# A change to a kernel

A Trainium2 kernel in Tile for eight cores. Each change is traced through the code before it is run; then its result is given, and at the end why.

## The inputs

From the reference program:

~~~python
D_MODEL = 1024
BATCH = 1
SEQ = 512
DEPTH = 1
GRID_W = 64
CTX_LEN = 256
D_A = D_MODEL
HEAD_A = 64
H_A = D_A // HEAD_A
R_W = 64
R_A = 64
R_G = 128
SHIFT_W = 3
GN_EPS = 64e-5
D_B = D_MODEL
CHUNK = 128
G_B = 8
C_B = D_B // G_B
N_EXP = 16
CAP_FACTOR = 2
D_FF = 2 * D_MODEL
N_RWKV = 3 * D_A + 2 * R_W + 2 * R_A + R_G
N_IN = N_RWKV + 2 * D_B + 2 * D_MODEL
ALPHA = (2 * DEPTH) ** 0.25
BETA = (8 * DEPTH) ** -0.25
LN_EPS = 1e-5
kernel_name = "hybrid_rwkv7_gmlp_ecmoe_diffusion_block"
_first_inputs = setup_float32
_narrow_inputs = setup_float32
~~~

The reference program's inputs, by name, type and shape, before any split over the cores:

~~~text
x: bfloat16 [1, 512, 1024]
c: bfloat16 [1, 1024]
ctx: bfloat16 [1, 256, 1024]
c_ctx: bfloat16 [1024]
ada_w: bfloat16 [1, 1024, 6144]
ada_b: bfloat16 [1, 6144]
w_in: bfloat16 [1, 1024, 7552]
shift_conv: bfloat16 [1, 3, 3456]
w0: bfloat16 [1, 2, 1024]
w2: bfloat16 [1, 2, 64, 1024]
a0: bfloat16 [1, 2, 1024]
a2: bfloat16 [1, 2, 64, 1024]
g2: bfloat16 [1, 128, 1024]
k_k: bfloat16 [1, 1024]
k_a: bfloat16 [1, 1024]
r_k: bfloat16 [1, 16, 64]
lnx_g: bfloat16 [1, 1024]
lnx_b: bfloat16 [1, 1024]
sgu_ln_g: bfloat16 [1, 1024]
sgu_ln_b: bfloat16 [1, 1024]
sgu_w: bfloat16 [1, 8, 128, 128]
sgu_b: bfloat16 [1, 8, 128]
w_branch_a: bfloat16 [1, 1024, 1024]
w_branch_b: bfloat16 [1, 1024, 1024]
w_out: bfloat16 [1, 1024, 1024]
ln1_g: bfloat16 [1, 1024]
ln1_b: bfloat16 [1, 1024]
router_w: bfloat16 [1, 1024, 16]
exp_w1: bfloat16 [1, 16, 1024, 2048]
exp_w3: bfloat16 [1, 16, 1024, 2048]
exp_w2: bfloat16 [1, 16, 2048, 1024]
ln2_g: bfloat16 [1, 1024]
ln2_b: bfloat16 [1, 1024]
~~~

## The kernel

This version passes the check below. Parts that the changes do not touch are left out, as marked.

~~~python
import math
import ml_dtypes
import numpy as np
import concourse.bass as bass
import concourse.tile as tile
from concourse import mybir
BF = mybir.dt.bfloat16
F32 = mybir.dt.float32
AF = mybir.ActivationFunctionType
OP = mybir.AluOpType
AX = mybir.AxisListType
ALL8 = ("core_a", "core_b", "hbm")
GROUPS = [list(range(8))]
C0 = math.exp(-0.5)
ALPHA = 2.0 ** 0.25
LN_EPS = 1e-5
GN_EPS = 64e-5
def input_shard_spec():
    last3 = (None, None, ALL8)
    last2 = (None, ALL8)
    return {
        "ada_w": last3,
# ... lines 23 to 61 left out
    hs = np.zeros((128, 64))
# ... lines 63 to 74 left out
def kernel(tc, ins, outs):
    nc = tc.nc
    V, S, G, T = nc.vector, nc.scalar, nc.gpsimd, nc.tensor
# ... lines 78 to 82 left out
    with tc.tile_pool(name="pers", bufs=1) as pers, \
         tc.tile_pool(name="ringA", bufs=4) as ringA, \
         tc.tile_pool(name="ps", bufs=8, space=bass.MemoryType.PSUM) as psp:
        def after(a, b):
            tc.add_manual_dep(a.ins, b.ins.name, mybir.DependencyInfo(mybir.DependencyClass.Sync, mybir.DependencyReason.DATA))
        def behind(a, b):
            tc.add_manual_dep(a.ins, b.ins.name, mybir.DependencyInfo(mybir.DependencyClass.NoSync, mybir.DependencyReason.SCHED_ONLY))
        def ps(shape, dt=F32):
            return psp.tile(shape, dt, tag="b", name="psb")
        cb = pers.tile([128, tb.shape[1]], BF, name="cb")
        cf = pers.tile([128, 576], F32, name="cf")
        ident = cb[:, 0:128]
# ... lines 95 to 97 left out
        identd = cb[:, 896:960]
# ... lines 99 to 102 left out
        identf = cf[:, 0:128]
# ... lines 104 to 106 left out
        negh = pers.tile([128, 8], F32, name="negh")
        G.memset(negh[:], -0.5)
        flip = [0]
        def evict(dst, src):
            flip[0] ^= 1
            if flip[0]:
                S.copy(dst, src)
            else:
                V.tensor_copy(dst, src)
        epsc = pers.tile([128, 2], F32, name="epsc")
# ... lines 117 to 119 left out
        def rsq(out, in_, eps):
            k = 0 if eps == LN_EPS else 1
            li = S.activation(out, in_, AF.Ln, bias=epsc[:, k:k + 1])
            behind(li, expset[-1])
            ei = S.activation(out, out, AF.Exp, scale=-0.5)
            behind(ei, expset[-1])
            return ei
        def rsqrt(out, in_, n, p=128):
            G.tensor_tensor(out, in_, negh[0:p, 0:n], OP.pow)
        def warm(t, n):
            if n:
                T.matmul(t[:, 0:n], ident, cb[:, 256:256 + n], start=True, stop=True, skip_group_check=True)
        def keep_warm(n, rhs=None, prev=None):
            t = ps([128, 512])
            for _ in range(n):
                rr = cb[:, 256:768] if rhs is None else rhs
                m = T.matmul(t[:, 0:rr.shape[1]], ident, rr, start=True, stop=True, skip_group_check=True)
                if prev is not None:
                    behind(m, prev)
# ... lines 139 to 147 left out
        NSLOT = 9
        wtile = []
        wdma = []
        def wload(pool, n):
            for _ in range(n):
                src = wsrc[len(wtile)]
                kn = src.shape[1]
                wt = pool.tile([128, kn, 4096 // kn], BF, tag="w", name="wt")
                wtile.append(wt)
                for j in range(4):
                    ks = slice(kn // 4 * j, kn // 4 * j + kn // 4)
                    di = nc.sync.dma_start(out=wt[:, ks, :], in_=src[:, ks, :])
                    if len(wdma) >= 4:
                        after(di, wdma[-4])
                    wdma.append(di)
        ringB_cm = tc.tile_pool(name="ringB", bufs=4, side="right")
        ringD_cm = tc.tile_pool(name="ringD", bufs=2, side="right")
        def tok_T(src3, pool, nm):
            pT = ps([128, 8, 64], BF)
            for r in range(8):
                T.transpose(pT[:, r, :], src3(r), ident[0:64, 0:64])
            sT = pool.tile([128, 8, 64], BF, name=nm)
            V.tensor_copy(sT[:], pT[:])
            return sT
        def wmm(sT, wj):
            pp = ps([128, 512])
            for r in range(8):
                for h in range(2):
                    T.matmul(pp[64 * h:64 * h + 64, :], sT[:, r, :], wbt[2 * wj + r // 4][:, r % 4, 512 * h:512 * h + 512],
                             start=(r == 0), stop=(r == 7), skip_group_check=True)
            return pp
        with tc.tile_pool(name="st", bufs=1) as st:
            crow = st.tile([16, 128], BF, name="crow")
# ... lines 181 to 183 left out
            mid_cm = tc.tile_pool(name="mid", bufs=1)
            mid = mid_cm.__enter__()
            early_cm = tc.tile_pool(name="early", bufs=1, side="right")
            early = early_cm.__enter__()
            hT = early.tile([128, 8, 768], BF, name="hT")
            win2 = early.tile([128, 8, 512], BF, name="win2")
            xt = early.tile([128, 6, 1024], BF, tag="xt", name="xt")
# ... lines 191 to 196 left out
            adab = st.tile([2, 768], BF, name="adab")
            nc.sync.dma_start(out=adab[:], in_=ins["ada_b"].broadcast_to([2, 768]))
            ada = early.tile([128, 8, 768], BF, tag="ada", name="ada")
# ... lines 200 to 203 left out
            win = early.tile([128, 8, 768], BF, name="win")
            nc.sync.dma_start(out=win[:, :, 384:768], in_=win_d[:, :, 3072:3456])
            rows = st.tile([32, 128], BF, name="rows")
            G.memset(rows[:], 0.0)
            csil = st.tile([16, 128], F32, name="csil")
            S.activation(csil[:], crow[:], AF.Sigmoid)
            crs = st.tile([16, 128], BF, name="crs")
            V.tensor_tensor(crs[:], csil[:], crow[:], OP.mult)
            stt = st.tile([128, 6, 2, 6], F32, name="stt")
            mv = st.tile([128, 6, 2], F32, name="mv")
            ve = st.tile([128, 6], F32, name="ve")
            rs = st.tile([128, 6], F32, name="rs")
# ... lines 216 to 225 left out
            cs = st.tile([128, 2, 8], BF, name="cs")
# ... lines 227 to 233 left out
            modsb = st.tile([2, 768], BF, name="modsb")
            V.tensor_tensor(modsb[:, 0:512], pm0[:], adab[:, 0:512], OP.add)
            modi = V.tensor_tensor(modsb[:, 512:768], pm1[:], adab[:, 512:768], OP.add)
            modall = early.tile([2, 8, 768], BF, name="modall")
            mb = pers.tile([128, 4, 512], BF, name="mb")
            sel2 = st.tile([2, 64], BF, name="sel2")
# ... lines 240 to 242 left out
            def htrans(k):
                pt = ps([128, 768], BF)
                for i in (4, 5, 0, 1, 2, 3):
                    T.transpose(pt[:, 128 * i:128 * i + 128], xt[:, i, 128 * k:128 * k + 128], ident)
                pts.append(pt)
            def hevict(k):
                pt = pts[k]
                if k in (0, 2, 5):
                    S.activation(hT[:, k, 0:512], pt[:, 0:512], AF.Identity, bias=mcol[:, k, 0:1], scale=mcol[:, 8 + k, 0:1])
                    S.activation(hT[:, k, 512:768], pt[:, 512:768], AF.Identity, bias=mcol[:, k, 1:2], scale=mcol[:, 8 + k, 1:2])
                else:
                    V.tensor_scalar(hT[:, k, 0:512], pt[:, 0:512], mcol[:, 8 + k, 0:1], mcol[:, k, 0:1], OP.mult, OP.add)
                    V.tensor_scalar(hT[:, k, 512:768], pt[:, 512:768], mcol[:, 8 + k, 1:2], mcol[:, k, 1:2], OP.mult, OP.add)
            for k in range(5):
                htrans(k)
            with tc.collective(replica_groups=GROUPS, shared_outs=[modall[:]], sems=1) as cc:
                inc = cc.remote_dma_broadcast_einops(modall[:], modsb[:], remote_sem=cc.sems[0], repeat="R p f -> S p R f")
                cc.wait_inc(cc.sems[0], inc, acquire=[modall[:]])
            modf = modall[:].rearrange("p r f -> p (r f)")
            keep_warm(20, cb[:, 0:256])
# ... lines 263 to 265 left out
            mcol = st.tile([128, 16, 2], F32, name="mcol")
# ... lines 267 to 283 left out
            w2s = st.tile([128, 128], BF, name="w2s")
            nc.sync.dma_start(out=w2s[:], in_=ins["w2"][0].rearrange("d r c -> (d r) c"))
            a2s = st.tile([128, 128], BF, name="a2s")
# ... lines 287 to 292 left out
            g2s = st.tile([128, 128], BF, name="g2s")
            nc.sync.dma_start(out=g2s[:], in_=ins["g2"][0])
            sguw = st.tile([128, 128], BF, name="sguw")
            nc.sync.dma_start(out=sguw[:], in_=ins["sgu_w"][0, 0])
            bvec = st.tile([128, 4, 128], BF, name="bvec")
# ... lines 298 to 304 left out
            def wbload(n):
                for _ in range(n):
                    src = wbsrc[len(wbt)]
                    wt = ringA.tile([128, 4, 1024], BF, tag="w", name="wb")
                    wbt.append(wt)
                    for j in range(2):
                        nc.sync.dma_start(out=wt[:, 2 * j:2 * j + 2, :], in_=src[:, 2 * j:2 * j + 2, :])
# ... lines 312 to 316 left out
            zp = early.tile([128, 6, 772], BF, name="zp")
            for c0 in (0, 513, 514, 771):
                G.memset(zp[:, :, c0:c0 + 1], 0.0)
            kS = st.tile([128, 768], BF, name="kS")
            vS = st.tile([128, 768], BF, name="vS")
            rS = st.tile([128, 512], BF, name="rS")
            dwT = early.tile([128, 768], BF, tag="dwT", name="dwT")
            daT = early.tile([128, 768], BF, tag="daT", name="daT")
            dgT = st.tile([128, 512], BF, name="dgT")
            XC = ((0, 512), (512, 768))
            sg, aa, lastsig = [], [], []
            def projA(c):
                px = ps([128, 512])
                for k in range(8):
                    T.matmul(px[:], win[:, k, 128 * c:128 * c + 128], hT[:, k, 0:512], start=(k == 0), stop=(k == 7))
                S.copy(zp[:, c, 1:513], px[:])
                if c in (0, 5):
                    return
                pcx = ps([128, 256])
                for k in range(8):
                    T.matmul(pcx[:], win[:, k, 128 * c:128 * c + 128], hT[:, k, 512:768], start=(k == 0), stop=(k == 7))
                V.tensor_copy(zp[:, c, 515:771], pcx[:])
            def projB(c, put):
                for lo, hi in XC if c not in (0, 5) else XC[:1]:
                    sx = ps([128, hi - lo])
                    o = 0 if lo == 0 else 514
                    for j in range(3):
                        T.matmul(sx[:], diag[:, 3 * c + j, :], zp[:, c, o + j:o + j + hi - lo], start=(j == 0), stop=(j == 2))
                    put(lo, hi, sx)
            def shiftG(c, dst, tmp):
                for lo, hi in XC if c not in (0, 5) else XC[:1]:
                    o = 0 if lo == 0 else 514
                    n = hi - lo
                    G.tensor_scalar(dst[:, lo:hi], zp[:, c, o:o + n], col[:, 3 * c:3 * c + 1], None, OP.mult)
                    for j in (1, 2):
                        G.tensor_scalar(tmp[:, lo:hi], zp[:, c, o + j:o + j + n], col[:, 3 * c + j:3 * c + j + 1], None, OP.mult)
                        G.tensor_tensor(dst[:, lo:hi], dst[:, lo:hi], tmp[:, lo:hi], OP.add)
            def decay(d):
                sgt = early.tile([128, 768], F32, name=f"sg{d}")
                at = early.tile([128, 768], BF, name=f"aa{d}")
                for lo, hi in XC:
                    pw = ps([128, hi - lo])
                    T.matmul(pw[:], w2s[64 * d:64 * d + 64, :], dwT[64 * d:64 * d + 64, lo:hi], start=True, stop=True)
                    S.activation(sgt[:, lo:hi], pw[:], AF.Sigmoid, bias=col[:, 18 + d:19 + d])
                    pa = ps([128, hi - lo])
                    T.matmul(pa[:], a2s[64 * d:64 * d + 64, :], daT[64 * d:64 * d + 64, lo:hi], start=True, stop=True)
                    lastsig.append(S.activation(at[:, lo:hi], pa[:], AF.Sigmoid, bias=col[:, 20 + d:21 + d]))
                sg.append(sgt)
                aa.append(at)
            def modrows():
                for j in range(4):
                    pr = ps([128, 512])
                    for h in range(2):
                        T.matmul(pr[64 * h:64 * h + 64, :], sel2[:], modf[:, 2048 + 1024 * j + 512 * h:2560 + 1024 * j + 512 * h], start=True, stop=True)
                    V.tensor_scalar(mb[:, j, :], pr[:], 1.0 if j == 2 else 0.0, None, OP.add)
            vput = lambda dst: (lambda lo, hi, sx: V.tensor_copy(dst[:, lo:hi], sx[:]))
            projA(3)
            prow = ps([128, 32], BF)
            T.transpose(prow[:], rows[:], ident[0:32, 0:32])
            col = st.tile([128, 32], F32, name="col")
            V.tensor_copy(col[:], prow[:])
            omka = st.tile([128, 1], F32, name="omka")
            V.tensor_scalar(omka[:], col[:, 23:24], -1.0, 1.0, OP.mult, OP.add)
            diag = early.tile([128, 18, 128], BF, name="diag")
            for j in (9, 10, 11, 12, 13, 14, 3, 4, 5, 0, 1, 2, 15, 16, 17):
                (V if j in (9, 10, 11, 12, 13, 14, 3, 4, 5) else G).tensor_scalar(diag[:, j, :], ident, col[:, j:j + 1], None, OP.mult)
            projA(4)
            modrows()
# ... lines 385 to 392 left out
            for d in range(2):
                tms.append(early.tile([128, 768], BF, tag=("dwT", "daT")[d], name=f"tms{d}"))
                G.tensor_scalar(tms[d][:], aa[d][:], col[:, 23:24], omka[:], OP.mult, OP.add)
                G.tensor_tensor(tms[d][:], tms[d][:], kS[:], OP.mult)
            tF = early.tile([128, 4, 768], F32, tag="ada", name="tF")
            tB = early.tile([128, 8, 768], BF, tag="xt", name="tB")
# ... lines 399 to 419 left out
            xsrc = st.tile([128, 4, 384], BF, name="xsrc")
            uv = st.tile([128, 4, 256], F32, name="uv")
            ef = st.tile([128, 4, 256], BF, name="ef")
            vst = st.tile([128, 4, 6], F32, name="vst")
            vmv = st.tile([128, 4, 2], F32, name="vmv")
            projB(5, lambda lo, hi, sx: S.copy(dgT[:, lo:hi], sx[:]))
            for i in range(4):
                pz = ps([128, 512])
                for k in range(8):
                    T.matmul(pz[:], hT[:, k, 128 * i:128 * i + 128], win2[:, k, :], start=(k == 0), stop=(k == 7))
                S.copy(ef[:, i, :], pz[:, 0:256])
                S.copy(xsrc[:, i, 0:256], pz[:, 256:512])
            cmask = mid.tile([128, 768], BF, name="cmask")
            G.memset(cmask[:], 1.0)
            G.memset(cmask[:].rearrange("p (n t) -> p n t", t=64)[:, :, 0:1], 0.0)
            rk = mid.tile([128, 512], BF, name="rk")
            PC = mid.tile([128, 2, 12], F32, name="PC")
            KR, BT, KT, Z, Bt, Kt = [], [], [], [], [], []
            ch3 = lambda t: t.rearrange("p (n t) -> p n t", t=64)
            for d in range(2):
                cum = tF[:, 0, :]
                ex = tF[:, 1, :]
                V.tensor_tensor_scan(cum[:], cmask[:], sg[d][:], 0.0, OP.mult, OP.add)
                pci = S.activation(PC[:, d, :], ch3(cum[:])[:, :, 63], AF.Exp, scale=-C0)
                behind(pci, pre)
                if d == 0:
                    V.tensor_tensor(ex[:], cum[:], sg[d][:], OP.subtract)
                    inn, exx = cum, ex
                else:
                    V.tensor_tensor(ch3(ex[:]), ch3(cum[:])[:, :, 63:64].to_broadcast([128, 12, 64]), ch3(cum[:]), OP.subtract)
                    inn = tF[:, 2, :]
                    V.tensor_tensor(inn[:], ex[:], sg[d][:], OP.add)
# ... lines 452 to 458 left out
                if d == 0:
                    er = mid.tile([128, 512], BF, name="er_")
                    behind(S.activation(er[:], inn[:, 0:512], AF.Exp, scale=-C0), pre)
                else:
                    er = e1
                kr = mid.tile([128, 2, 768], BF, name=f"kr{d}")
                bt = mid.tile([128, 768], BF, name=f"bt{d}")
                kt = mid.tile([128, 768], BF, name=f"kt{d}")
# ... lines 467 to 469 left out
                V.tensor_tensor(kr[:, 1, 0:512], rS[:], er[:, 0:512], OP.mult)
                (G if d else V).tensor_tensor(tm[:], kk[:], aa[d][:], OP.mult)
                V.tensor_tensor(bt[:], tm[:], e2[:], OP.mult)
                if d == 0:
                    V.scalar_tensor_tensor(rk[:], tm2[:, 0:512], col[:, 24:25], rS[:], OP.mult, OP.mult)
                V.tensor_tensor(kt[:], tm2[:], e2[:], OP.mult)
                KR.append(kr); BT.append(bt); KT.append(kt)
            early_cm.__exit__(None, None, None)
            rw_cm = tc.tile_pool(name="rw", bufs=1, reuse_waits="tile")
            rw = rw_cm.__enter__()
            ringB = ringB_cm.__enter__()
            wload(ringB, 4)
            HP = (slice(0, 64), slice(64, 128))
            AT = [rw.tile([128, 2, 6, 4, 64], BF, name=f"AT{d}") for d in range(2)]
            inv_cm = tc.tile_pool(name="inv", bufs=1, side="right", reuse_waits="tile")
            inv = inv_cm.__enter__()
            AA = inv.tile([128, 2, 2, 6, 64], BF, name="AA")
            XT = rw.tile([128, 2, 2, 6, 64], BF, name="XT")
            XX = inv.tile([128, 2, 2, 6, 64], BF, name="XX")
            GTs = [inv.tile([128, 2, 2, 6, 64], BF, name=f"GT{q}") for q in range(4)]
            def gzero(q):
                b = 2 << q
                for d in range(2):
                    gv = GTs[q][:, d].rearrange("p h i (n w b) -> p (h i n) w b", w=2, b=b)[:, :, d, :]
                    S.activation(gv, cb[:, 0:384].rearrange("p (x b) -> p x b", b=b), AF.Copy, scale=0.0)
            gzero(0)
            bc6 = lambda m: m.unsqueeze(1).to_broadcast([128, 6, 64])
            def psw_(n=0):
                t = ps([128, 512])
                warm(t[:], n)
                return t
            def couple(d, h, src, a0):
                hp = HP[h]
                pA = psw_(256 if a0 == 0 else 0)
                pv4 = pA[:].rearrange("p (i a t) -> p i a t", i=4, a=2)
                for i in range(4):
                    for c in range(2):
                        tk = slice(128 * i + 64 * c, 128 * i + 64 * c + 64)
                        T.matmul(pv4[HP[c], i, :, :], src[d][hp, tk], KR[d][hp, :, tk], start=True, stop=True, skip_group_check=True)
                dst = AT[d][:, h, 0:4, a0:a0 + 2, :].rearrange("p i a t -> p i (a t)")
                msk = mk[d][:, 64 * a0:64 * a0 + 128].unsqueeze(1).to_broadcast([128, 4, 128])
                pv3 = pv4.rearrange("p i a t -> p i (a t)")
                if a0 == 0:
                    V.tensor_tensor(dst, pv3, msk, OP.mult)
                else:
                    S.copy(dst, pv3)
                    G.tensor_tensor(dst, dst, msk, OP.mult)
                pC = psw_()
                pc3 = pC[:, 0:128].rearrange("p (i t) -> p i t", i=2)
                for ii in range(2):
                    for c in range(2):
                        tk = slice(512 + 128 * ii + 64 * c, 512 + 128 * ii + 64 * c + 64)
                        T.matmul(pc3[HP[c], ii, :], src[d][hp, tk], KR[d][hp, 0, tk], start=True, stop=True, skip_group_check=True)
                V.tensor_tensor(AT[d][:, h, 4:6, a0, :], pc3, msk[:, 0:2, 0:64], OP.mult)
            for d in range(2):
                for h in range(2):
                    hp = HP[h]
                    pA = psw_(256)
                    pa3 = pA[:, 0:384].rearrange("p (i t) -> p i t", i=6)
                    for i in range(6):
                        for c in range(2):
                            tk = slice(128 * i + 64 * c, 128 * i + 64 * c + 64)
                            T.matmul(pa3[HP[c], i, :], KR[d][hp, 0, tk], BT[d][hp, tk], start=True, stop=True, skip_group_check=True)
                    V.tensor_tensor(AA[:, d, h, :, :], pa3, bc6(mkT[d]), OP.mult)
                    G.tensor_tensor(XX[:, d, h, :, :], AA[:, d, h, :, :], bc6(pairm), OP.mult)
                for h in range(2):
                    G.tensor_tensor(XX[:, d, h, :, :], XX[:, d, h, :, :], bc6(identd), OP.add)
                for h in range(2):
                    couple(d, h, BT, 0)
                    V.tensor_tensor(XT[:, d, h, :, :], AT[d][:, h, :, 0, :], bc6(identd), OP.add)
            for d in range(2):
                for h in range(2):
                    couple(d, h, KT, 2)
            for q in range(1, 4):
                gzero(q)
            vtok = mid.tile([128, 6, 128], BF, name="vtok")
            jobs = []
            def tokmajor(src, dst):
                pt = ps([128, 6, 128], BF)
                for i in range(6):
                    T.transpose(pt[:, i, :], src[:, 128 * i:128 * i + 128], ident)
                S.copy(dst, pt[:])
            for d in range(2):
                Z.append(mid.tile([128, 6, 256], BF, name=f"z{d}"))
                Bt.append(mid.tile([128, 6, 128], BF, name=f"btk{d}"))
                Kt.append(mid.tile([128, 6, 128], BF, name=f"ktk{d}"))
            jobs.append((vS[:], vtok[:]))
            for d in range(2):
                jobs.append((KR[d][:, 0, :], Z[d][:, :, 0:128]))
            for d in range(2):
                jobs.append((BT[d][:], Bt[d][:]))
            for d in range(2):
                jobs.append((KT[d][:], Kt[d][:]))
            acts = [S.activation(dgT[:], dgT[:], AF.Sigmoid)]
            acts.append(S.activation(uv[:], ef[:], AF.Erf, scale=1.0 / math.sqrt(2.0)))
            acts.append(S.activation(xsrc[:, :, 0:256], xsrc[:, :, 0:256], AF.Sigmoid))
            for a in acts:
                behind(a, lastexp)
                behind(a, e1i)
            for lv in range(5):
                GT = GTs[lv % 4]
                bsz = 2 << lv
                nb = 32 // bsz
                def half(ap, w):
                    if len(ap.shape) == 2:
                        return ap.rearrange("p (n w b) -> p n w b", w=2, b=bsz)[:, :, w, :]
                    return ap.rearrange("p i (n w b) -> p i n w b", w=2, b=bsz)[:, :, :, w, :]
                blk = lambda ap: ap.rearrange("p i (n b) -> p i n b", b=bsz)
                for d in range(2):
                    for h in range(2):
                        pg_ = ps([128, 6, 32])
                        for i in range(6):
                            for q in HP:
                                T.matmul(pg_[q, i, :], AA[q, d, h, i, :], half(XT[q, d, h, i, :], 1 - d), start=True, stop=True)
                        V.tensor_tensor(half(GT[:, d, h, :, :], 1 - d), blk(pg_[:]),
                                        half(lvm(d, lv), 1 - d).unsqueeze(1).to_broadcast([128, 6, nb, bsz]), OP.mult)
                        if h == 1 and jobs:
                            tokmajor(*jobs.pop(0))
                for d in range(2):
                    for h in range(2):
                        px_ = ps([128, 6, 32])
                        for i in range(6):
                            for q in HP:
                                T.matmul(px_[q, i, :], XX[q, d, h, i, :], half(GT[q, d, h, i, :], 1 - d), start=True, stop=True, skip_group_check=True)
                        V.tensor_tensor(half(XT[:, d, h, :, :], 1 - d), half(XT[:, d, h, :, :], 1 - d), blk(px_[:]), OP.add)
                        if lv < 4:
                            py_ = ps([128, 6, 32])
                            for i in range(6):
                                for q in HP:
                                    T.matmul(py_[q, i, :], GT[q, d, h, i, :], half(XX[q, d, h, i, :], d), start=True, stop=True, skip_group_check=True)
                            V.tensor_tensor(half(XX[:, d, h, :, :], d), half(XX[:, d, h, :, :], d), blk(py_[:]), OP.add)
                if lv == 1:
                    for i in range(4):
                        V.scalar_tensor_tensor(uv[:, i, :], uv[:, i, :], 1.0, ef[:, i, :], OP.add, OP.mult)
                        V.bn_stats(vst[:, i, :], uv[:, i, 128:256])
                        V.bn_aggr(vmv[:, i, :], vst[:, i, :])
                    vsq = st.tile([128, 4], F32, name="vsq")
                    vstat = st.tile([128, 4, 2], F32, name="vstat")
                    V.tensor_tensor(vsq[:], vmv[:, :, 0], vmv[:, :, 0], OP.mult)
                    V.tensor_tensor(vstat[:, :, 1], vmv[:, :, 1], vsq[:], OP.add)
                    V.tensor_copy(vstat[:, :, 0], vmv[:, :, 0])
                    pvs = ps([8, 128])
                    T.transpose(pvs[:], vstat[:].rearrange("p a b -> p (a b)"), identf)
                    vsT = st.tile([8, 128], F32, name="vsT")
                    V.tensor_copy(vsT[:], pvs[:])
                    vsall = st.tile([8, 8, 128], F32, name="vsall")
                    with tc.collective(replica_groups=GROUPS, shared_outs=[vsall[:]], sems=1) as cc:
                        inc = cc.remote_dma_broadcast_einops(vsall[:], vsT[:], remote_sem=cc.sems[0], repeat="R p f -> S p R f")
                        cc.wait_inc(cc.sems[0], inc, acquire=[vsall[:]])
                    for w in (4, 2, 1):
                        G.tensor_tensor(vsall[:, 0:w, :], vsall[:, 0:w, :], vsall[:, w:2 * w, :], OP.add)
                if lv == 0:
                    for d in range(2):
                        for i0, n in ((0, 4), (4, 2)):
                            pA = ps([128, 4, 128])
                            for i in range(n):
                                for h in range(2):
                                    for q in HP:
                                        T.matmul(pA[q, i, 64 * h:64 * h + 64], AT[d][q, h, i0 + i, 2, :],
                                                 vtok[q, i0 + i, 64 * h:64 * h + 64], start=True, stop=True)
                            S.copy(Z[d][:, i0:i0 + n, 128:256], pA[:, 0:n, :])
            inv_cm.__exit__(None, None, None)
            ringD = ringD_cm.__enter__()
            wload(ringD, 2)
            for d in range(2):
                for i2 in range(3):
                    pz = ps([128, 2, 2, 128])
                    zv = Z[d][:, 2 * i2:2 * i2 + 2, :].rearrange("p i (a b) -> p i a b", a=2)
                    for i in range(2):
                        for h in range(2):
                            hs = slice(64 * h, 64 * h + 64)
                            for q in HP:
                                T.matmul(pz[q, i, :, hs], XT[q, d, h, 2 * i2 + i, :], zv[q, i, :, hs], start=True, stop=True)
                    evict(zv, pz[:])
            psw = ps([128, 128], BF)
            T.transpose(psw[:], sguw[:], ident)
            sguT = st.tile([128, 128], BF, name="sguT")
            V.tensor_scalar(sguT[:], psw[:], 0.5, None, OP.mult)
            hsb = st.tile([128, 1], F32, name="hsb")
            V.tensor_scalar(hsb[:], col[:, 25:26], 0.5, None, OP.mult)
            pvg = ps([128, 4, 2])
            T.transpose(pvg[:].rearrange("p a b -> p (a b)"), vsall[:, 0, :], identf[0:8, 0:8])
            vg = st.tile([128, 4, 2], F32, name="vg")
            V.tensor_scalar(vg[:], pvg[:], 0.125, None, OP.mult)
            vm2 = st.tile([128, 4], F32, name="vm2")
            V.tensor_tensor(vm2[:], vg[:, :, 0], vg[:, :, 0], OP.mult)
            V.tensor_tensor(vm2[:], vg[:, :, 1], vm2[:], OP.subtract)
            V.tensor_scalar(vm2[:], vm2[:], 0.0, 4.0 * LN_EPS, OP.max, OP.add)
            vrs = st.tile([128, 4], F32, name="vrs")
            rsqrt(vrs[:], vm2[:], 4)
            vnb = st.tile([128, 4], F32, name="vnb")
            V.scalar_tensor_tensor(vnb[:], vg[:, :, 0], -1.0, vrs[:], OP.mult, OP.mult)
            Md = rw.tile([128, 2, 2, 6, 64], BF, name="Md")
            for d in range(2):
                for c in range(2):
                    q = HP[c]
                    pM = ps([128, 6, 64])
                    for i in range(6):
                        for h in range(2):
                            hs = HP[h]
                            T.matmul(pM[hs, i, :], Z[d][q, i, hs], Bt[d][q, i, hs], start=True, stop=True)
                    evict(Md[:, d, c, :, :], pM[:])
            Q = rw.tile([128, 2, 4, 2, 64], BF, name="Q")
            for d in range(2):
                for c in range(2):
                    q = HP[c]
                    pQ = ps([128, 4, 64])
                    for i in range(4):
                        for h in range(2):
                            T.matmul(pQ[HP[h], i, :], Z[d][q, i, HP[h]], AT[d][q, h, i, 1, :], start=True, stop=True)
                    if c == 0:
                        V.tensor_tensor(Q[:, d, :, c, :], pQ[:], KR[d][:, 1, 0:512].rearrange("p (a c b) -> p a c b", a=4, c=2)[:, :, c, :], OP.add)
                    else:
                        S.copy(Q[:, d, :, c, :], pQ[:])
                        G.tensor_tensor(Q[:, d, :, c, :], Q[:, d, :, c, :], KR[d][:, 1, 0:512].rearrange("p (a c b) -> p a c b", a=4, c=2)[:, :, c, :], OP.add)
            vn = st.tile([128, 4, 128], BF, name="vn")
            for i in range(4):
                S.activation(uv[:, i, 128:256], uv[:, i, 128:256], AF.Identity, bias=vnb[:, i:i + 1], scale=vrs[:, i:i + 1])
            G.tensor_tensor(uv[:, :, 128:256], uv[:, :, 128:256], bvec[:, 2:3, :].to_broadcast([128, 4, 128]), OP.mult)
            vni = G.tensor_tensor(vn[:], uv[:, :, 128:256], bvec[:, 3:4, :].to_broadcast([128, 4, 128]), OP.add)
            pb = ps([128, 4, 2])
            for i in range(4):
                T.matmul(pb[:, i, :], rk[:, 128 * i:128 * i + 128], hones, start=True, stop=True)
            bon = rw.tile([128, 8], F32, name="bon")
            S.copy(bon[:], pb[:].rearrange("p a b -> p (a b)"))
            pg = ps([128, 4, 128])
            for i in range(4):
                T.matmul(pg[:, i, :], dgT[:, 128 * i:128 * i + 128], g2s[:], start=True, stop=True)
            pgs = rw.tile([128, 4, 128], F32, name="pgs")
            S.copy(pgs[:], pg[:])
            bv = rw.tile([128, 8, 64], F32, name="bv")
            gp = rw.tile([128, 4, 128], F32, name="gp")
            bvf = bv[:].rearrange("p (a h) v -> p a (h v)", h=2)
            G.tensor_tensor(bv[:], vtok[:, 0:4, :].rearrange("p a (h v) -> p (a h) v", h=2), bon[:].unsqueeze(2).to_broadcast([128, 8, 64]), OP.mult)
            G.tensor_tensor(bvf, bvf, bvec[:, 1:2, :].to_broadcast([128, 4, 128]), OP.add)
            gpi = G.tensor_tensor(gp[:], pgs[:], bvec[:, 0:1, :].to_broadcast([128, 4, 128]), OP.mult)
            G.tensor_tensor(bvf, bvf, pgs[:], OP.mult)
            behind(gpi, vni)
            pY = []
            for h in range(2):
                py = ps([128, 4, 64])
                pY.append(py)
                for i in range(4):
                    for d in range(2):
                        for c in range(2):
                            q = HP[c]
                            T.matmul(py[q, i, :], AT[d][q, h, i, 1, :], Z[d][q, i, 128 + 64 * h:192 + 64 * h],
                                     start=(i + d == 0), stop=False, skip_group_check=True)
                            T.matmul(py[q, i, :], AT[d][q, h, i, 3, :], vtok[q, i, HP[h]], start=False, stop=False, skip_group_check=True)
            expset.append(S.preload_act_table_set("natural_log_exp_and_others"))
            for a in acts:
                behind(expset[-1], a)
            pN = [[ps([128, 6, 64]) for c in range(2)] for d in range(2)]
            for d in range(2):
                for c in range(2):
                    q = HP[c]
                    for i in range(6):
                        for h in range(2):
                            hs = HP[h]
                            T.matmul(pN[d][c][hs, i, :], Kt[d][q, i, hs], vtok[q, i, hs], start=(i == 0), stop=False, skip_group_check=True)
                            lastn = T.matmul(pN[d][c][hs, i, :], Bt[d][q, i, hs], Z[d][q, i, 128 + 64 * h:192 + 64 * h], start=False, stop=False, skip_group_check=True)
            STx = rw.tile([128, 2, 12, 64], BF, name="STx")
            order = {0: [8, 9, 10, 11, 0, 1, 2, 3, 4, 5, 6, 7], 1: [11, 10, 9, 8, 7, 6, 5, 4, 3, 2, 1, 0]}
            prev = [None, None]
            for s in range(11):
                for d in range(2):
                    ch = order[d][s]
                    i, c = ch // 2, ch % 2
                    dst = STx[:, d, order[d][s + 1], :]
                    if s > 0:
                        for hs in HP:
                            T.matmul(pN[d][c][hs, i, :], ident[hs, hs], prev[d][hs, :], start=False, stop=False, skip_group_check=True)
                        for hs in HP:
                            lastm = T.matmul(pN[d][c][hs, i, :], Md[hs, d, c, i, :], prev[d][hs, :], start=False, stop=True, skip_group_check=True)
                    vi = V.tensor_scalar(dst, pN[d][c][:, i, :], PC[:, d, ch:ch + 1], None, OP.mult)
                    if s == 0:
                        after(vi, lastn)
                    prev[d] = dst
                if s == 7:
                    pyg = ps([128, 4, 128])
                    for i in range(4):
                        behind(T.matmul(pyg[:, i, :], sguT[:], vn[:, i, :], start=True, stop=True), lastm)
                    V.scalar_tensor_tensor(xsrc[:, :, 256:384], pyg[:], hsb[:], uv[:, :, 0:128], OP.add, OP.mult)
                    xg = st.tile([64, 8, 384], BF, name="xg")
                    with tc.collective(replica_groups=GROUPS, shared_outs=[xg[:]], sems=1) as cc:
                        inc = cc.remote_dma_broadcast_einops(
                            xg[:], xsrc[:],
                            remote_sem=cc.sems[0], rearrange="R (S p) i c -> S (i p) R c")
                        cc.wait_inc(cc.sems[0], inc, acquire=[xg[:]])
            for h in range(2):
                hs = HP[h]
                for d in range(2):
                    for ch in order[d][4:]:
                        i, c = ch // 2, ch % 2
                        T.matmul(pY[h][HP[c], i, :], Q[hs, d, i, c, :], STx[hs, d, ch, :],
                                         start=False, stop=(d == 1), skip_group_check=True)
            mg = pers.tile([128, 512], BF, name="mg")
            gts = pers.tile([128, 4, 256], BF, name="gts")
            for h in range(2):
                nc.sync.dma_start(out=gts[64 * h:64 * h + 64, :, :], in_=xg[:, 4 * h:4 * h + 4, 0:256])
            xo = pers.tile([128, 512], BF, name="xo")
# ... lines 771 to 777 left out
            gst = rw.tile([128, 8, 6], F32, name="gst")
            gmv = rw.tile([128, 8, 2], F32, name="gmv")
            yr = rw.tile([128, 8], F32, name="yr")
            yc = rw.tile([128, 4, 2, 64], F32, name="yc")
            ynb = rw.tile([128, 4], F32, name="ynb")
            for h in range(2):
                q4 = slice(4 * h, 4 * h + 4)
                for i in range(4):
                    V.bn_stats(gst[:, 4 * h + i, :], pY[h][:, i, :])
                for i in range(4):
                    V.bn_aggr(gmv[:, 4 * h + i, :], gst[:, 4 * h + i, :])
                rsq(yr[:, q4], gmv[:, q4, 1], GN_EPS)
            for i in range(4):
# ... lines 791 to 796 left out
            ya = pers.tile([128, 4, 128], BF, name="ya")
# ... lines 798 to 801 left out
            yax = pers.tile([64, 8, 128], BF, name="yax")
            with tc.collective(replica_groups=GROUPS, shared_outs=[yax[:]], sems=1) as cc:
                inc = cc.remote_dma_broadcast_einops(
                    yax[:], ya[:],
                    remote_sem=cc.sems[0], rearrange="R (S p) i c -> S (i p) R c")
                cc.wait_inc(cc.sems[0], inc, acquire=[yax[:]])
        late_cm = tc.tile_pool(name="late", bufs=1)
        late = late_cm.__enter__()
        x1 = late.tile([128, 512], F32, name="x1")
        h2 = late.tile([128, 512], BF, name="h2")
        lnv = late.tile([128, 4, 512], BF, name="lnv")
# ... lines 813 to 815 left out
        rwt = late.tile([128, 8, 16], BF, name="rwt")
        S.dma_start(out=rwt[:], in_=ins["router_w"][0].rearrange("(k p) e -> p k e", p=128))
        selT = late.tile([128, 4, 128], BF, name="selT")
        ye = late.tile([128, 1024], BF, name="ye")
        afx = late.tile([2, 512], F32, name="afx")
        h2all = late.tile([128, 4, 1024], BF, tag="hp", name="h2all")
        ringC_cm = tc.tile_pool(name="ringC", bufs=NSLOT)
        ringC = ringC_cm.__enter__()
        wload(ringC, NSLOT)
        def ln_rows(pool, src, tmp, out_, gi, bi, tag):
            bst = pool.tile([128, 6], F32, name=f"bst{tag}")
            bmv = pool.tile([128, 2], F32, name=f"bmv{tag}")
            bms = pool.tile([128, 2], F32, name=f"bms{tag}")
            bvr = pool.tile([128, 1], F32, name=f"bvr{tag}")
# ... lines 830 to 841 left out
        def half_T(pool, src, nm):
            res = pool.tile([128, 8, 64], BF, name=nm)
            for h in range(2):
                pT = ps([128, 4, 64], BF)
                for r in range(4):
                    T.transpose(pT[:, r, :], src[64 * h:64 * h + 64, 128 * r:128 * r + 128], ident[64 * h:64 * h + 64, 64 * h:64 * h + 64])
                (S.copy if h else V.tensor_copy)(res[:, 4 * h:4 * h + 4, :], pT[:])
            return res
        with tc.tile_pool(name="mix", bufs=1) as mx:
            tmpm = mx.tile([128, 512], F32, name="tmpm")
            mgb = mx.tile([128, 512], BF, name="mgb")
# ... lines 853 to 866 left out
            nmx = mx.tile([64, 1], F32, name="nmx")
            V.reduce_max(nmx[:], pl[:], axis=AX.X)
            V.tensor_scalar(nmx[:], nmx[:], -1.0, None, OP.mult)
            af = mx.tile([64, 16], F32, name="af")
            asum = mx.tile([64, 1], F32, name="asum")
# ... lines 872 to 878 left out
            afT = mx.tile([16, 64], F32, name="afT")
            V.tensor_copy(afT[:], paT[:])
            with tc.collective(replica_groups=GROUPS, shared_outs=[afx[:], h2all[:]], sems=2) as cc:
# ... lines 882 to 886 left out
                i1 = cc.remote_dma_broadcast_einops(afx[:], afT[:], remote_sem=cc.sems[1], rearrange="R (S e) (i p) -> S e (i R p)", sizes={"p": 16})
                cc.wait_inc(cc.sems[0], i0, acquire=[h2all[:]])
                cc.wait_inc(cc.sems[1], i1, acquire=[afx[:]])
        with tc.tile_pool(name="moe", bufs=1) as me:
            pcl = ps([128, 4, 2])
            for i in range(4):
                T.transpose(pcl[:, i, :], afx[:, 128 * i:128 * i + 128], identf[0:2, 0:2])
            acol = me.tile([128, 2, 4], F32, name="acol")
# ... lines 895 to 900 left out
            r1 = me.tile([128, 2, 4], F32, name="r1")
            junks = [me.tile([128, 512], BF, name=f"junk{q}") for q in range(3)]
            G.memset(r1[:], 0.0)
            sel = me.tile([128, 4, 2, 64], BF, name="sel")
            selg = me.tile([128, 4, 2, 64], BF, name="selg")
# ... lines 906 to 911 left out
            xeT = me.tile([128, 8, 128], BF, name="xeT")
# ... lines 913 to 919 left out
            part = late.tile([128, 4, 2, 512], BF, tag="hp", name="part")
            hid = me.tile([128, 2048], BF, name="hid")
            hidT = me.tile([128, 16, 128], BF, name="hidT")
            sl1 = me.tile([128, 512], F32, name="sl1")
            def hid_T(f):
                ph = ps([128, 4, 128], BF)
                for k in range(4):
                    T.transpose(ph[:, k, :], hid[:, 128 * (4 * f + k):128 * (4 * f + k) + 128], ident)
                V.tensor_copy(hidT[:, 4 * f:4 * f + 4, :], ph[:])
# ... lines 929 to 970 left out
        with tc.tile_pool(name="fin", bufs=1) as me:
            prx = me.tile([128, 8, 512], BF, name="prx")
            with tc.collective(replica_groups=GROUPS, shared_outs=[prx[:]], sems=2) as cc:
# ... lines 974 to 976 left out
                for h in range(2):
                    cc.wait_inc(cc.sems[h], incs[h], acquire=[prx[64 * h:64 * h + 64, :, :]])
            fo = me.tile([128, 512], F32, name="fo")
            pf = ps([128, 512])
# ... lines 981 to 988 left out
            ob = me.tile([128, 512], BF, name="ob")
            ln_rows(me, fo[:], fo[:], ob[:], lnv[:, 2, :], lnv[:, 3, :], "c")
            oall = me.tile([128, 4, 2, 512], BF, name="oall")
            od = outs[0][0].rearrange("(i q) f -> q i f", q=128)
            with tc.collective(replica_groups=GROUPS, shared_outs=[oall[:]], sems=2) as cc:
                incs = [cc.remote_dma_broadcast_einops(oall[:, :, h, :], ob[64 * h:64 * h + 64, :], remote_sem=cc.sems[h],
                                                       repeat="R (i p) c -> S (R p) i c", sizes={"p": 16}) for h in range(2)]
                for h in range(2):
                    cc.wait_inc(cc.sems[h], incs[h], acquire=[oall[:, :, h, :]])
            for h in range(2):
                (nc.sync, S)[h].dma_start(out=od[:, :, 512 * h:512 * h + 512], in_=oall[:, :, h, :])
# ... lines 1000 to 1003 left out
~~~

## The check

Each version is built for the chip and then run in the instruction-level simulator with its race detector on. The run must end, and the outputs must be finite and agree with the reference within bounds. A version can fail by a data race, a semaphore race, a deadlock, NaN or inf, wrong values, a read of memory that it has not written, or a refusal by the build. The simulator fills memory that was never written with NaN and refuses most reads of bytes that still belong to an earlier tile. Tile gives a tile its slot at its first write; tiles of one tag take their slots in the order in which the code first writes them, while other ready work may be reordered; a deadlock over slots is found when the kernel is built.

## Change 1, to the kernel above

~~~diff
--- before.py
+++ after.py
@@ -434,7 +434,7 @@
             G.memset(cmask[:].rearrange("p (n t) -> p n t", t=64)[:, :, 0:1], 0.0)
             rk = mid.tile([128, 512], BF, name="rk")
             PC = mid.tile([128, 2, 12], F32, name="PC")
-            KR, BT, KT, Z, Bt, Kt = [], [], [], [], [], []
+            KR, BT, KT, Z, Kt = [], [], [], [], []
             ch3 = lambda t: t.rearrange("p (n t) -> p n t", t=64)
             for d in range(2):
                 cum = tF[:, 0, :]
@@ -480,7 +480,7 @@
             ringB = ringB_cm.__enter__()
             wload(ringB, 4)
             HP = (slice(0, 64), slice(64, 128))
-            AT = [rw.tile([128, 2, 6, 4, 64], BF, name=f"AT{d}") for d in range(2)]
+            AT = [rw.tile([128, 2, 6, 5, 64], BF, name=f"AT{d}") for d in range(2)]
             inv_cm = tc.tile_pool(name="inv", bufs=1, side="right", reuse_waits="tile")
             inv = inv_cm.__enter__()
             AA = inv.tile([128, 2, 2, 6, 64], BF, name="AA")
@@ -548,16 +548,15 @@
                 pt = ps([128, 6, 128], BF)
                 for i in range(6):
                     T.transpose(pt[:, i, :], src[:, 128 * i:128 * i + 128], ident)
-                S.copy(dst, pt[:])
+                S.copy(dst, pt[:] if len(dst.shape) == 3 else pt[:].rearrange("p i (h t) -> p i h t", h=2))
             for d in range(2):
                 Z.append(mid.tile([128, 6, 256], BF, name=f"z{d}"))
-                Bt.append(mid.tile([128, 6, 128], BF, name=f"btk{d}"))
                 Kt.append(mid.tile([128, 6, 128], BF, name=f"ktk{d}"))
             jobs.append((vS[:], vtok[:]))
             for d in range(2):
                 jobs.append((KR[d][:, 0, :], Z[d][:, :, 0:128]))
             for d in range(2):
-                jobs.append((BT[d][:], Bt[d][:]))
+                jobs.append((BT[d][:], AT[d][:, :, :, 4, :].rearrange("p h i t -> p i h t")))
             for d in range(2):
                 jobs.append((KT[d][:], Kt[d][:]))
             acts = [S.activation(dgT[:], dgT[:], AF.Sigmoid)]
@@ -585,6 +584,28 @@
                                         half(lvm(d, lv), 1 - d).unsqueeze(1).to_broadcast([128, 6, nb, bsz]), OP.mult)
                         if h == 1 and jobs:
                             tokmajor(*jobs.pop(0))
+                        if h == 0 and 1 <= lv <= 2:
+                            i = 2 * lv - 2 + d
+                            V.scalar_tensor_tensor(uv[:, i, :], uv[:, i, :], 1.0, ef[:, i, :], OP.add, OP.mult)
+                            V.bn_stats(vst[:, i, :], uv[:, i, 128:256])
+                            V.bn_aggr(vmv[:, i, :], vst[:, i, :])
+                        if h == 0 and d == 0 and lv == 3:
+                            vsq = st.tile([128, 4], F32, name="vsq")
+                            vstat = st.tile([128, 4, 2], F32, name="vstat")
+                            V.tensor_tensor(vsq[:], vmv[:, :, 0], vmv[:, :, 0], OP.mult)
+                            V.tensor_tensor(vstat[:, :, 1], vmv[:, :, 1], vsq[:], OP.add)
+                            V.tensor_copy(vstat[:, :, 0], vmv[:, :, 0])
+                if lv == 3:
+                    pvs = ps([8, 128])
+                    T.transpose(pvs[:], vstat[:].rearrange("p a b -> p (a b)"), identf)
+                    vsT = st.tile([8, 128], F32, name="vsT")
+                    S.copy(vsT[:], pvs[:])
+                    vsall = st.tile([8, 8, 128], F32, name="vsall")
+                    with tc.collective(replica_groups=GROUPS, shared_outs=[vsall[:]], sems=1) as cc:
+                        inc = cc.remote_dma_broadcast_einops(vsall[:], vsT[:], remote_sem=cc.sems[0], repeat="R p f -> S p R f")
+                        cc.wait_inc(cc.sems[0], inc, acquire=[vsall[:]])
+                    for w in (4, 2, 1):
+                        G.tensor_tensor(vsall[:, 0:w, :], vsall[:, 0:w, :], vsall[:, w:2 * w, :], OP.add)
                 for d in range(2):
                     for h in range(2):
                         px_ = ps([128, 6, 32])
@@ -598,26 +619,6 @@
                                 for q in HP:
                                     T.matmul(py_[q, i, :], GT[q, d, h, i, :], half(XX[q, d, h, i, :], d), start=True, stop=True, skip_group_check=True)
                             V.tensor_tensor(half(XX[:, d, h, :, :], d), half(XX[:, d, h, :, :], d), blk(py_[:]), OP.add)
-                if lv == 1:
-                    for i in range(4):
-                        V.scalar_tensor_tensor(uv[:, i, :], uv[:, i, :], 1.0, ef[:, i, :], OP.add, OP.mult)
-                        V.bn_stats(vst[:, i, :], uv[:, i, 128:256])
-                        V.bn_aggr(vmv[:, i, :], vst[:, i, :])
-                    vsq = st.tile([128, 4], F32, name="vsq")
-                    vstat = st.tile([128, 4, 2], F32, name="vstat")
-                    V.tensor_tensor(vsq[:], vmv[:, :, 0], vmv[:, :, 0], OP.mult)
-                    V.tensor_tensor(vstat[:, :, 1], vmv[:, :, 1], vsq[:], OP.add)
-                    V.tensor_copy(vstat[:, :, 0], vmv[:, :, 0])
-                    pvs = ps([8, 128])
-                    T.transpose(pvs[:], vstat[:].rearrange("p a b -> p (a b)"), identf)
-                    vsT = st.tile([8, 128], F32, name="vsT")
-                    V.tensor_copy(vsT[:], pvs[:])
-                    vsall = st.tile([8, 8, 128], F32, name="vsall")
-                    with tc.collective(replica_groups=GROUPS, shared_outs=[vsall[:]], sems=1) as cc:
-                        inc = cc.remote_dma_broadcast_einops(vsall[:], vsT[:], remote_sem=cc.sems[0], repeat="R p f -> S p R f")
-                        cc.wait_inc(cc.sems[0], inc, acquire=[vsall[:]])
-                    for w in (4, 2, 1):
-                        G.tensor_tensor(vsall[:, 0:w, :], vsall[:, 0:w, :], vsall[:, w:2 * w, :], OP.add)
                 if lv == 0:
                     for d in range(2):
                         for i0, n in ((0, 4), (4, 2)):
@@ -660,28 +661,27 @@
             vnb = st.tile([128, 4], F32, name="vnb")
             V.scalar_tensor_tensor(vnb[:], vg[:, :, 0], -1.0, vrs[:], OP.mult, OP.mult)
             Md = rw.tile([128, 2, 2, 6, 64], BF, name="Md")
+            Q = rw.tile([128, 2, 4, 2, 64], BF, name="Q")
             for d in range(2):
+                pX = ps([128, 2, 2, 64])
                 for c in range(2):
                     q = HP[c]
-                    pM = ps([128, 6, 64])
-                    for i in range(6):
-                        for h in range(2):
-                            hs = HP[h]
-                            T.matmul(pM[hs, i, :], Z[d][q, i, hs], Bt[d][q, i, hs], start=True, stop=True)
-                    evict(Md[:, d, c, :, :], pM[:])
-            Q = rw.tile([128, 2, 4, 2, 64], BF, name="Q")
-            for d in range(2):
-                for c in range(2):
-                    q = HP[c]
-                    pQ = ps([128, 4, 64])
+                    pM = ps([128, 4, 2, 64])
                     for i in range(4):
                         for h in range(2):
-                            T.matmul(pQ[HP[h], i, :], Z[d][q, i, HP[h]], AT[d][q, h, i, 1, :], start=True, stop=True)
+                            T.matmul(pM[HP[h], i, :, :], Z[d][q, i, HP[h]], AT[d][q, h, i, 1:5:3, :], start=True, stop=True)
+                    for i in range(2):
+                        for h in range(2):
+                            T.matmul(pX[HP[h], c, i, :], Z[d][q, 4 + i, HP[h]], AT[d][q, h, 4 + i, 4, :], start=True, stop=True)
+                    V.tensor_tensor(Md[:, d, c, 0:4, :], pM[:, :, 1, :], identd.unsqueeze(1).to_broadcast([128, 4, 64]), OP.add)
+                    krv = KR[d][:, 1, 0:512].rearrange("p (a c b) -> p a c b", a=4, c=2)[:, :, c, :]
                     if c == 0:
-                        V.tensor_tensor(Q[:, d, :, c, :], pQ[:], KR[d][:, 1, 0:512].rearrange("p (a c b) -> p a c b", a=4, c=2)[:, :, c, :], OP.add)
+                        V.tensor_tensor(Q[:, d, :, c, :], pM[:, :, 0, :], krv, OP.add)
                     else:
-                        S.copy(Q[:, d, :, c, :], pQ[:])
-                        G.tensor_tensor(Q[:, d, :, c, :], Q[:, d, :, c, :], KR[d][:, 1, 0:512].rearrange("p (a c b) -> p a c b", a=4, c=2)[:, :, c, :], OP.add)
+                        S.copy(Q[:, d, :, c, :], pM[:, :, 0, :])
+                        G.tensor_tensor(Q[:, d, :, c, :], Q[:, d, :, c, :], krv, OP.add)
+                for c in range(2):
+                    V.tensor_tensor(Md[:, d, c, 4:6, :], pX[:, c, :, :], identd.unsqueeze(1).to_broadcast([128, 2, 64]), OP.add)
             vn = st.tile([128, 4, 128], BF, name="vn")
             for i in range(4):
                 S.activation(uv[:, i, 128:256], uv[:, i, 128:256], AF.Identity, bias=vnb[:, i:i + 1], scale=vrs[:, i:i + 1])
@@ -727,7 +727,7 @@
                         for h in range(2):
                             hs = HP[h]
                             T.matmul(pN[d][c][hs, i, :], Kt[d][q, i, hs], vtok[q, i, hs], start=(i == 0), stop=False, skip_group_check=True)
-                            lastn = T.matmul(pN[d][c][hs, i, :], Bt[d][q, i, hs], Z[d][q, i, 128 + 64 * h:192 + 64 * h], start=False, stop=False, skip_group_check=True)
+                            lastn = T.matmul(pN[d][c][hs, i, :], AT[d][q, h, i, 4, :], Z[d][q, i, 128 + 64 * h:192 + 64 * h], start=False, stop=False, skip_group_check=True)
             STx = rw.tile([128, 2, 12, 64], BF, name="STx")
             order = {0: [8, 9, 10, 11, 0, 1, 2, 3, 4, 5, 6, 7], 1: [11, 10, 9, 8, 7, 6, 5, 4, 3, 2, 1, 0]}
             prev = [None, None]
@@ -737,8 +737,6 @@
                     i, c = ch // 2, ch % 2
                     dst = STx[:, d, order[d][s + 1], :]
                     if s > 0:
-                        for hs in HP:
-                            T.matmul(pN[d][c][hs, i, :], ident[hs, hs], prev[d][hs, :], start=False, stop=False, skip_group_check=True)
                         for hs in HP:
                             lastm = T.matmul(pN[d][c][hs, i, :], Md[hs, d, c, i, :], prev[d][hs, :], start=False, stop=True, skip_group_check=True)
                     vi = V.tensor_scalar(dst, pN[d][c][:, i, :], PC[:, d, ch:ch + 1], None, OP.mult)
~~~

### Trace

1. The hunks, in order.
 - `Bt` leaves the list initialiser.
 - `AT` grows from `[128, 2, 6, 4, 64]` to `[128, 2, 6, 5, 64]` (pool `rw`).
 - `tokmajor` takes a 4-D `dst`. The `btk{d}` tiles leave `mid`, and the two `BT` jobs write `AT[d][:, :, :, 4, :]`.
 - The SGU statistics move into the GT loop of levels 1 to 3. The `vsall` collective moves from the end of level 1 to the middle of level 3, and `vsT` is copied by ScalarE. The old block goes.
 - `Md` and `Q` share `pM` `[128, 4, 2, 64]` per (d, c). The chunks i = 4, 5 go to `pX` `[128, 2, 2, 64]`, one per d. The identity is added into `Md`.
 - The `lastn` matmul reads `AT[..., 4, :]`.
 - The identity matmul leaves the recurrence.

2. Space. One `AT` goes from 2·6·4·64·2 = 6144 bytes to 7680, so two add 3072. Each removed `btk` is 6·128·2 = 1536, so two free 3072. `mid` lies below `rw` on the same side, so the end of `rw` does not move.

3. Does any name still use `Bt`? Its readers were the `pM` matmul and the `lastn` matmul, and both now read `AT[d][q, h, i, 4, :]`. The append and the job are replaced as well. No leftover name remains.

4. Does slot 4 hold the same data? `AT[d][:, :, :, 4, :]` is (p, h, i, t) = (128, 2, 6, 64), and `"p h i t -> p i h t"` makes it (128, 6, 2, 64). The source is `pt[:].rearrange("p i (h t) -> p i h t", h=2)`, the same shape. So `AT[p, h, i, 4, t]` = `pt[p, i, 64h+t]`, the old `Bt[q, i, hs]`. The other jobs have 3-D destinations and take the old branch. ScalarE may read bf16 from PSUM, by the Trainium skill's PSUM page.

5. Is slot 4 written before it is read? Jobs pop at `h == 1`, two per level: level 0 takes vS and KR0, level 1 KR1 and BT0, level 2 BT1 and KT0, level 3 KT1. Both BT jobs are written by level 2, and the readers come after level 4.

6. Does a new read reach an unwritten part of `AT`? `couple` writes a = 0..3 only for i = 0..3. For i = 4, 5 it writes only `a0`, that is 0 and 2, so a = 1, 3 there hold nothing. The new `1:5:3` selects a = 1 and 4 with `for i in range(4)`, and the i = 4, 5 matmuls read a = 4 alone. Closed by those loop bounds.

7. The statistics. `i = 2 * lv - 2 + d` gives 0, 1 at level 1 and 2, 3 at level 2. `vsq` and `vstat` are formed at level 3, d = 0, after all four `vmv` rows. The reused `i` is set after the inner `for i in range(6)` has ended, so no loop is disturbed. `pvs` is written after the d loop, reads `vstat`, and is released by `S.copy(vsT[:], pvs[:])`. Does the slot order close a cycle? The `pg_` tiles before it need only VectorE, and the `px_` tiles after it wait only for slots that VectorE or ScalarE frees. None of those evictions needs a later PSUM tile. `vsall` is next read at `pvg`, after level 4.

8. `Md` with the identity. `identd` is `cb[:, 896:960]`, the 64-column diagonal that the passing code adds to `XT` and `XX` on both partition halves. Formerly `ident[hs, hs]` and `Md[hs, ...]` were both applied to `prev`; now I + M is applied once. The sum is rounded to bf16, a relative error of about 2^-9, the size of the rounding that `STx` already gets. Each VectorE add has one PSUM input and one SBUF input, which is legal. For s > 0 the sole matmul has `start=False`, and the bits were set by the `pN` matmuls. Values look sound.

9. The banks of the merged block. `pM` is 4·2·64·4 = 2048 bytes, exactly one bank. `pX` is 2·2·64·4 = 1024 bytes, within one bank. Every matmul there has `start=True, stop=True` on its own columns, so clearing bits loses no sum.

10. Which PE rows write each bank? The operands are `Z[d][q, ...]` and `AT[d][q, ...]` with `q = HP[c]`: c = 0 is row tile 0 (partitions 0-63), c = 1 is row tile 64. `pM` is created inside `for c`, so each `pM` has one row tile. `pX = ps([128, 2, 2, 64])` stands outside `for c`. For d = 0 the PE issues:
 - c = 0: eight matmuls to `pM`, then four from rows 0-63 to `pX[HP[h], 0, i, :]`;
 - c = 1: eight matmuls to a new `pM`, then four from rows 64-127 to `pX[HP[h], 1, i, :]`.
 Both values of h occur for both c, so all four quadrants of the one bank are written from both row tiles. The columns are disjoint (0-127 and 128-255), but the Trainium skill's PSUM page says that different row tiles may not access one bank at the same time, that software must order them, and that disjoint columns of a bank still collide.

11. Does anything order those two sets? All writers are TensorE instructions, so Tile gives them queue order only, and that is not enough across row tiles. A wait between them could help if it covered the c = 0 `pX` writes. The c = 1 `pM` needs a slot, but with eight slots it waits for the reader of some older tile. The VectorE reader of the c = 0 `pM` waits for that tile's matmuls, which were issued before the four `pX` ones. The only readers of `pX` are the `Md[:, d, c, 4:6, :]` adds, which come after both c. No wait covers the first four.

12. Might the eight matmuls in between serve as order? They run on row tile 64, which may overlap row tile 0, and they carry no completion wait for it. The Trainium skill's TensorE page does state that matmuls complete in program order, which makes an actual overlap on the chip doubtful, but the bank rule asks for synchronisation. The passing code guards a longer gap: `after(vi, lastn)` makes the first recurrence writes to `pN` from row tile `hs` follow the writes from row tile `q`, although 48 matmuls of d = 1 lie between for `pN[0][1]`. The removed code gave each c its own `pM` and `pQ`.

13. The other same-bank tiles. `pg_`, `px_` and `pz` write `[q]` from rows q, so different row tiles go to different quadrants. In `pN`, the removed identity matmul had the same row tile as the remaining `Md` one, and the chain through `prev[d]` still starts behind `lastn`. No further fault there.

14. Forecast. Layout, initialisation, space and slot order hold, and the rounding of `Md` is a small risk. The first fault expected is a PSUM bank conflict on `pX`: row tiles 0 and 64 write the same bank and quadrants with no semaphore between them. It would be reported as a data race, for d = 0 first. The remaining doubt is whether the detector accepts queue order over the eight matmuls in between.

Verdict before the run: it fails with a data race (chance of passing: 17 in 100).

### Result

The version failed with a data race.

~~~text
concourse.bass_interp.WorkerRaceCondition: Worker process crashed during simulation: 2 (exit code 1), 3 (exit code 1), 4 (exit code 1), 5 (exit code 1), 6 (exit code 1), 7 (exit code 1), 8 (exit code 1)
Worker 2 raised bass_rust.PsumBankConflict: PSUM bank conflict (core 1): PE WRITE(psb_2021) and the earlier PE WRITE(psb_2021) both use PSUM bank 5, partitions 0-31, and nothing orders them: the earlier instruction is PE instruction #2498 and engine PE is only synchronized with PE instructions through #2425. PSUM collision: two Tensor Engine matmuls from different row tiles (stationary operands at SBUF partitions 0 and 64, tiling mode 64x64) write the same PSUM bank quadrant (partitions 0-63 and 0-63) without ordering. The PE array runs different row tiles of one tiling mode concurrently; on t [cut]
Prior Instruction I-2033 :  PE Matmult out=[dt.float32@psb_2021_set+64:[[256, 64], [1, 64]]] in=[dt.bfloat16@AT0_766_set+1856:[[3840, 64], [1, 64]], dt.bfloat16@z0_995_set+1280:[[1536, 64], [1, 64]]] start_tensor_calc=True stop_tensor_calc=True tile_size=(64, 64) tile_position=(0, 0) ldweights=False  layer=timed_kernel
Current Instruction I-2046 :  PE Matmult out=[dt.float32@psb_2021_set+128:[[256, 64], [1, 64]]] in=[dt.bfloat16@AT0_766_set+247296:[[3840, 64], [1, 64]], dt.bfloat16@z0_995_set+99328:[[1536, 64], [1, 64]]] start_tensor_calc=True stop_tensor_calc=True tile_size=(64, 64) tile_position=(64, 0) ldweights=False  layer=timed_kernel
Prior Instruction Traceback:
File "kernel.py", line 675, in kernel
T.matmul(pX[HP[h], c, i, :], Z[d][q, 4 + i, HP[h]], AT[d][q, h, 4 + i, 4, :], start=True, stop=True)
~~~

## Trying a fix

Step 10 found this fault: in psb_2021 (`pX`), I-2033 uses position (0, 0) and I-2046 uses (64, 0), both on bank 5, partitions 0-31. PE is synchronized only through #2425, before #2498. Each `c` needs its own bank, as the removed tiles had.

~~~diff
--- before.py
+++ after.py
@@ -664,8 +664,8 @@
             Q = rw.tile([128, 2, 4, 2, 64], BF, name="Q")
             for d in range(2):
-                pX = ps([128, 2, 2, 64])
                 for c in range(2):
                     q = HP[c]
                     pM = ps([128, 4, 2, 64])
+                    pX = ps([128, 2, 64])
                     for i in range(4):
                         for h in range(2):
@@ -673,5 +673,5 @@
                     for i in range(2):
                         for h in range(2):
-                            T.matmul(pX[HP[h], c, i, :], Z[d][q, 4 + i, HP[h]], AT[d][q, h, 4 + i, 4, :], start=True, stop=True)
+                            T.matmul(pX[HP[h], i, :], Z[d][q, 4 + i, HP[h]], AT[d][q, h, 4 + i, 4, :], start=True, stop=True)
                     V.tensor_tensor(Md[:, d, c, 0:4, :], pM[:, :, 1, :], identd.unsqueeze(1).to_broadcast([128, 4, 64]), OP.add)
                     krv = KR[d][:, 1, 0:512].rearrange("p (a c b) -> p a c b", a=4, c=2)[:, :, c, :]
@@ -681,6 +681,5 @@
                         S.copy(Q[:, d, :, c, :], pM[:, :, 0, :])
                         G.tensor_tensor(Q[:, d, :, c, :], Q[:, d, :, c, :], krv, OP.add)
-                for c in range(2):
-                    V.tensor_tensor(Md[:, d, c, 4:6, :], pX[:, c, :, :], identd.unsqueeze(1).to_broadcast([128, 2, 64]), OP.add)
+                    V.tensor_tensor(Md[:, d, c, 4:6, :], pX[:], identd.unsqueeze(1).to_broadcast([128, 2, 64]), OP.add)
             vn = st.tile([128, 4, 128], BF, name="vn")
             for i in range(4):
~~~

Each `pX` now has one row tile, and a later tile in its slot waits for its VectorE reader. The block uses four `pX` tiles instead of two, eight PSUM tiles with `pM`; their readers need no later tile, so no slot cycle is expected. `pY` and `pN` then hold six of the eight slots, as before. The stop hid everything after this point, chiefly the bf16 rounding of I + M over the recurrence, which remains a modest risk. Chance of passing: 86 in 100.

The patched version passed the check.

The run confirms that one `pX` per `c` removes the conflict and that no fault behind it stopped the check; the patched version was not run on a chip. The patch cures the fault by separating banks and adds no wait by hand. It gives up only the sharing of one `pX` between the two passes. The merged `pM`, slot 4 of `AT` and the folded identity stay. The run tested the hunks together, so it proves none of them alone.

## Why change 1 failed

The rule that decides the case comes from the Trainium skill's PSUM page: different row tiles may not access one bank at the same time, and software must synchronise them. Before the change, `pM` and `pQ` were taken inside `for c`, so each bank had writes from one row tile, and reuse of a slot waited for the tile's reader.

On a chip, such overlapping writes raise error 1004 or give wrong sums. Whether these two overlap, with nine matmuls between them, is not run.

The trace in hindsight. The forecast was right. Step 10 found the two row tiles in one `pX` and step 11 the missing wait.

Step 7 is false at "`vsall` is next read at `pvg`, after level 4": the `G.tensor_tensor(vsall[:, 0:w, :], ...)` adds read it in the same level 3 block. They are later reads of the `acquire=` buffer, so they wait for the count.

Step 8 rests on left-out lines for the contents of `identd`.

The result settles step 14's doubt: queue order over the matmuls between does not satisfy the detector. The patched version's pass settles, for the simulator, that the layout of slot 4, the moved statistics and the rounding of `Md` are acceptable together, since it keeps them all.

To carry over. When a change merges per-half PSUM tiles into one, check the start partition of the matmul operands for every write to that bank: writes from different row tiles of one tiling mode to the same quadrants need a wait or an explicit drain between them even on disjoint columns.
